# A change to a kernel

A Trainium2 kernel in raw Bass. Each change is traced through the code before it is run; then its result is given, and at the end why.

## The inputs

From the reference program:

~~~python
D_MODEL = 1024
BATCH = 1
SEQ = 512
DEPTH = 2
MEM_LEN = 256
GROUP_WIDTH = D_MODEL // 2
N_GROUPS = 4
MIX_WIDTH = N_GROUPS * GROUP_WIDTH
SWA_HEADS = 8
SWA_KV_HEADS = 2
SWA_HEAD_DIM = GROUP_WIDTH // SWA_HEADS
WINDOW = 128
REL_BUCKETS = 32
REL_MAX_DIST = 128
GDN_HEADS = 4
GDN_HEAD_DIM = GROUP_WIDTH // GDN_HEADS
GDN_CONV = 4
GDN_CHUNK = 64
MLA_HEADS = 4
MLA_NOPE_DIM = 128
MLA_ROPE_DIM = 64
MLA_V_DIM = GROUP_WIDTH // MLA_HEADS
MLA_Q_RANK = D_MODEL // 4
MLA_KV_RANK = D_MODEL // 8
ROPE_THETA = 10000.0
Q_BLOCK = 128
MEM_HEADS = 4
MEM_HEAD_DIM = GROUP_WIDTH // MEM_HEADS
RMS_EPS = 1e-6
NEG_INF = -1e30
IN_SPLITS = (
    SWA_HEADS * SWA_HEAD_DIM,
    SWA_KV_HEADS * SWA_HEAD_DIM,
    SWA_KV_HEADS * SWA_HEAD_DIM,
    GROUP_WIDTH,
    3 * GROUP_WIDTH,
    GDN_HEADS,
    GDN_HEADS,
    GROUP_WIDTH,
    MLA_Q_RANK,
    MLA_KV_RANK,
    MLA_ROPE_DIM,
    GROUP_WIDTH,
    MEM_HEADS * MEM_HEAD_DIM,
    GROUP_WIDTH,
)
D_IN = sum(IN_SPLITS)
~~~

The reference program's inputs, by name, type and shape:

~~~text
x: float32 [1, 512, 1024]
mem: float32 [1, 256, 1024]
positions: int32 [1, 512]
rel_bias: float32 [32, 8]
norm_pre: float32 [2, 1024]
norm_post: float32 [2, 1024]
w_in: float32 [2, 1024, 5320]
attn_sinks: float32 [2, 8]
gdn_conv_w: float32 [2, 4, 1536]
gdn_a_log: float32 [2, 4]
gdn_dt_bias: float32 [2, 4]
gdn_norm: float32 [2, 128]
mla_q_norm: float32 [2, 256]
mla_kv_norm: float32 [2, 128]
mla_w_uq: float32 [2, 256, 768]
mla_w_ukv: float32 [2, 128, 1024]
mem_norm: float32 [2, 1024]
mem_w_kv: float32 [2, 1024, 1024]
w_out: float32 [2, 2048, 1024]
~~~

## The kernel

This version passes the check below. Parts that the changes do not touch are left out, as marked.

~~~python
from contextlib import ExitStack
import itertools
import math
import numpy as np
import concourse.bass as bass
from concourse import mybir
F32 = mybir.dt.float32
F32R = mybir.dt.float32r
BF16 = mybir.dt.bfloat16
I32 = mybir.dt.int32
ALU = mybir.AluOpType
ACT = mybir.ActivationFunctionType
AX = mybir.AxisListType
P = 128
S, D, DEPTH, MEM = 512, 1024, 2, 256
T = S // P
KD = D // P
GW = D // 2
NH = 4
SWA_H, SWA_D = 8, 64
NOPE, ROPE = 128, 64
BUCKETS, MAX_DIST = 32, 128
CH = 64
LEVELS = 6
EPS = 1e-6
NEG = -1e30
BANKS = 8
FB = 512
CONV = 4
OFF = {}
# ... lines 31 to 36 left out
D_IN = _at
CONST_AT = {}
def constants():
    i = np.arange(P)
    same = (i[:, None] // CH) == (i[None, :] // CH)
    cols = []
    def put(name, a):
        CONST_AT[name] = (sum(c.shape[1] for c in cols), a.shape[1])
        cols.append(np.asarray(a, np.float32))
# ... lines 46 to 56 left out
    inv_freq = np.float32(1.0) / np.power(np.float32(10000.0), np.arange(0, ROPE, 2, dtype=np.float32) / ROPE)
    put("inv_freq", inv_freq[i % 32][:, None])
    put("rope_sign", np.where(i % 64 < 32, -1.0, 1.0)[:, None])
    half = BUCKETS // 2
# ... lines 61 to 65 left out
CONSTS = constants()
WC = KD * P
RAW_SLOTS, SPLIT_SLOTS = 4, 2
OUT_K = list(range(12, 16)) + list(range(4, 8)) + list(range(8, 12)) + list(range(0, 4))
MIX_SLOTS = 4
GATES = [f"{g}.{j}" for g in ("d_z", "b_z", "c_z", "a_z") for j in range(4)]
MIX_AT = {f"{g}.{j}": 4 * n + j for n, g in enumerate(("a_z", "b_z", "c_z", "d_z")) for j in range(4)}
UNITS = [("D", h, tp, 2, MEM) for h in range(NH) for tp in range(2)]
# ... lines 74 to 76 left out
GROUPS = [("D", h) for h in range(NH)] + [("C", h) for h in range(NH)] + [("A", blk) for blk in range(T)]
GROUP_OF = [GROUPS.index(u[:2]) for u in UNITS]
FIRST_UNIT = [GROUP_OF.index(g) for g in range(len(GROUPS))]
LAST_UNIT = [max(i for i, x in enumerate(GROUP_OF) if x == g) for g in range(len(GROUPS))]
A_UNITS = [i for i, u in enumerate(UNITS) if u[0] == "A"]
LN_EXP = "natural_log_exp_and_others"
SCALE = {"D": float(P) ** -0.5, "C": float(NOPE + ROPE) ** -0.5, "A": 1.0}
def attention(units, fillers=()):
    steps, fillers = [], list(fillers)
# ... lines 86 to 100 left out
def mixed(*runs):
    return [x for row in itertools.zip_longest(*runs) for x in row if x is not None]
STEPS = mixed([("proj", f"mk.{h}") for h in range(NH)], [("xt", t) for t in range(T)])
# ... lines 104 to 132 left out
CHUNKS, CHUNK_USER = [], {}
# ... lines 134 to 177 left out
TASKS = [t for s in STEPS for t in tasks_of(s)]
TASK_AT = {name: i for i, (name, _) in enumerate(TASKS)}
assert len(TASK_AT) == len(TASKS)
PARTIAL = [s for s in STEPS if s in [("mv", c) for c in range(3)] + [("out", n) for n in range(15)]]
def nth(kind, i):
    return [x for k, x in STEPS if k == kind].index(i) + 1
def freed(i):
    who = TASKS[i][1]
    return who, sum(w == who for _, w in TASKS[:i + 1])
# ... lines 187 to 196 left out
        elif kind in ("l2", "qg", "delta_out", "c_norm"):
            uses.append((f"{kind}{i}", "th"))
    return uses
TH = th_uses()
TH_AT = {name: i for i, (name, _) in enumerate(TH)}
def sq_uses():
    uses = []
    for kind, i in STEPS:
        if kind == "square":
            group, j = i
            uses.append((f"sq {group}{j}", f"cn{j // 2}" if group == "c" else f"{group}{j}"))
    return uses
SQ = sq_uses()
SQ_AT = {name: i for i, (name, _) in enumerate(SQ)}
N_PARAM_ROWS = KD + KD + 2 + 1 + 1 + 12 * CONV
PRE, MEMN, CQN, CKVN, GDNN, CONVW = 0, KD, 2 * KD, 2 * KD + 2, 2 * KD + 3, 2 * KD + 4
class Memory:
    def __init__(self, nc, ctx):
        def sb(name, shape, dt=F32):
            return ctx.enter_context(nc.sbuf_tensor(name, shape, dt))
        self.consts = sb("consts", [P, CONSTS.shape[1]])
# ... lines 218 to 224 left out
        self.cosT = sb("cosT", [P, S])
        self.sinT = sb("sinT", [P, S])
        self.pad = sb("pad", [P, 2, S + 4])
        self.th = sb("th", [P, 2, S])
        self.sq = sb("sq", [P, 2, S])
        self.prow = sb("param_rows", [N_PARAM_ROWS, P])
        self.pcol = sb("param_cols", [P, N_PARAM_ROWS])
# ... lines 232 to 236 left out
        self.mem_hi, self.mem_lo = (self.h_lo[:, 4 * i:4 * i + 4, :].rearrange("p k s -> p (k s)").rearrange(
            "p (k c) -> p k c", k=KD) for i in range(2))
        self.ps = ctx.enter_context(nc.psum_tensor("ps", [P, BANKS, FB], F32))
        self._sem = lambda name: ctx.enter_context(nc.semaphore(name))
    def view(self, at, *shape):
        n = int(np.prod(shape))
        v = self.arena[:, at:at + n]
        if len(shape) == 2:
            v = v.rearrange("p (a b) -> p a b", b=shape[1])
        elif len(shape) == 3:
            v = v.rearrange("p (a b c) -> p a b c", b=shape[1], c=shape[2])
        return v
    def const(self, name):
        at, n = CONST_AT[name]
        return self.consts[:, at:at + n]
def heads(ap):
    return ap.rearrange("p (h c) -> p h c", h=NH)
def pieces(w, l, name, slot):
    def weights(src):
        return w[src][bass.ds(l, 1)]
    group, j = (name.split(".") + ["0"])[:2]
    j = int(j)
    n = 8 if name == "ab" else P
    grid = slot[:, 0:KD * n].rearrange("p (k c) -> p k c", k=KD)
    def cols(c0, n, at, src="w_in"):
        return grid[:, :, at:at + n], weights(src)[:, :, c0:c0 + n].rearrange("a (k p) c -> p (a k) c", p=P)
    if group == "mk":
        return [cols(j * P, P, 0, "mem_w_kv")]
    if group == "mv":
        return [(slot.rearrange("p (k c) -> p k c", k=2),
                 weights("mem_w_kv")[:, 2 * j * P:2 * (j + 1) * P, GW:2 * GW].rearrange("a (k p) c -> p (a k) c", p=P))]
    if group == "ckv":
        return [cols(OFF["c_kv"], P, 0)]
    if group == "kr":
        return [cols(OFF["c_kr"], ROPE, ROPE * i) for i in range(2)]
    if group == "krs":
        return [cols(OFF["c_kr"] + 32 * (1 - i % 2), 32, 32 * i) for i in range(4)]
    if group in ("ak", "av", "ab"):
        return [cols(OFF[{"ak": "a_k", "av": "a_v", "ab": "b_ab"}[group]], n, 0)]
    if group in ("a_q", "a_z"):
        return [cols(OFF[group] + 256 * half + 64 * j, 64, 64 * half) for half in range(2)]
    if group == "out":
        k = OUT_K[j]
        if k < 4:
            return [(slot[64 * half:64 * half + 64, :],
                     weights("w_out")[:, 256 * half + 64 * k:256 * half + 64 * k + 64, :].rearrange("a p c -> (a p) c"))
                    for half in range(2)]
        return [(slot, weights("w_out")[:, k * P:(k + 1) * P, :].rearrange("a p c -> (a p) c"))]
    return [cols(OFF[group] + j * P, P, 0)]
def load_rows(eng, m, w, l, sem):
    for name, at, n in (("norm_pre", PRE, KD), ("mem_norm", MEMN, KD), ("mla_q_norm", CQN, 2), ("mla_kv_norm", CKVN, 1),
                        ("gdn_norm", GDNN, 1)):
        eng.dma_start(m.prow[at:at + n, :], w[name][bass.ds(l, 1)].rearrange("a (k p) -> (a k) p", p=P)).then_inc(sem, 16)
    eng.dma_start(m.prow[CONVW:CONVW + 12 * CONV, :],
                  w["gdn_conv_w"][bass.ds(l, 1)].rearrange("a t (j p) -> (a t j) p", p=P)).then_inc(sem, 16)
def load_scalars(eng, m, w, l, sem):
    for dst, name in ((m.alog, "gdn_a_log"), (m.dtb, "gdn_dt_bias"), (m.sink, "attn_sinks")):
        eng.dma_start(dst, w[name][bass.ds(l, 1)].partition_broadcast(P).rearrange("p a c -> p (a c)")).then_inc(sem, 16)
def prologue(nc, m, w, ctx, args, bias_dram, mem_dram):
    x, mem, positions, rel_bias, consts = args
    sem = m._sem
    s_const, s_x, s_mem, s_pos, s_rb, s_bias_out = (sem(n) for n in (
        "const_in", "x_in", "mem_in", "pos_in", "rb_in", "bias_out"))
    s_rows, s_scal, s_chunk, s_hi, s_rest, s_memhi = (sem(n) for n in (
        "pro_rows_in", "pro_scalars_in", "pro_chunks_in", "pro_w_rounded", "pro_w_split", "pro_mem_rounded"))
    s_pcol, s_gained, s_memout = sem("pro_cols_ready"), sem("pro_mem_gained"), sem("mem_out")
    s_chain, s_stat, s_mact, s_xs, s_steps, s_fill, s_free, s_trig, s_tab, s_sel, s_delta, s_zero, s_posf = (sem(n) for n in (
        "pro_chain", "mem_sums", "mem_rstd", "mem_scaled", "steps_ready", "pro_filled", "pro_freed",
        "angles_ready", "trig_ready", "masked", "delta_ready", "rb_zero", "posf_ready"))
    SLAB = 64
    PER = 16
    steps = [m.arena[:, 4096 * b:4096 * (b + 1)].bitcast(BF16).rearrange("p (k q) -> p k q", q=P) for b in range(2)]
    stage = m.view(8192, 7, 8, P)
    memr = m.view(8192 + 7168, 2, D)
    hs = m.mix[:, 0:8, :].rearrange("p k s -> p (k s)")
    memT = m.mix[:, 8:12, :].rearrange("p k s -> p (k s)").rearrange("p (k c) -> p k c", k=KD)
    posi = hs[:, 0:512].bitcast(I32)
    posf = hs[:, 512:1024]
    wini = hs[:, 1024:1280].bitcast(I32)
    winf = hs[:, 1280:1536]
    ang, kk, red = hs[:, 1536:2048], hs[:, 2048:2560], hs[:, 2560:3072]
    ang2 = hs[:, 3072:3584]
    rb, rbp, dl, r1, r2 = (hs[:, 3584 + 8 * i:3592 + 8 * i] for i in range(5))
    parts = hs[:, 3640:3652].bitcast(BF16)
    mem_gained = m.mix[:, 12:16, :].rearrange("p k s -> p (k s)").rearrange("p (k c) -> p k c", k=KD)
    junk = m.sq[:, :, :].rearrange("p a s -> p (a s)")
    ss, lg, rs = m.small[:, 32:34], m.small[:, 34:36], m.small[:, 36:38]
    tasks = [("mem", mt, kh) for mt in range(2) for kh in range(2)]
    tasks += [("params",)]
    first = len(tasks)
    tasks += [("bias", sl, g, part) for sl in range(4) for g in range(1 if sl < 2 else 0, 4) for part in range(SLAB // PER)]
    with nc.Block() as block:
        @block.sync
        def _(sp):
            sp.dma_start(m.consts[:, :], consts[:, :]).then_inc(s_const, 16)
            sp.dma_start(memr, mem[0].rearrange("(t p) d -> p t d", p=P)).then_inc(s_mem, 16)
            sp.dma_start(posi, positions[0:1, :].partition_broadcast(P).rearrange("p a s -> p (a s)")).then_inc(s_pos, 16)
            for g in range(4):
                lo = max(g - 1, 0) * P
                n = P if g == 0 else 2 * P
                sp.dma_start(wini[32 * g:32 * g + 32, 2 * P - n:2 * P],
                             positions[0:1, lo:lo + n].partition_broadcast(32).rearrange("p a s -> p (a s)")).then_inc(s_pos, 16)
            sp.wait_ge(s_zero, 2)
            for g in range(4):
                sp.dma_start(rb[32 * g:32 * g + 32, :], rel_bias[:, :]).then_inc(s_rb, 16)
                sp.dma_start(rbp[32 * g + 1:32 * g + 32, :], rel_bias[0:BUCKETS - 1, :]).then_inc(s_rb, 16)
            load_rows(sp, m, w, 0, s_rows)
            for i in range(RAW_SLOTS):
                for dst, src in pieces(w, 0, CHUNKS[i], m.w_raw[:, i, :]):
                    sp.dma_start(dst, src).then_inc(s_chunk, 16)
            load_scalars(sp, m, w, 0, s_scal)
            sp.dma_start(m.x[:, :, :], x[0].rearrange("(t p) d -> p t d", p=P)).then_inc(s_x, 16)
            sp.wait_ge(s_free, first - 1)
            sp.dma_start(mem_dram[:, :, :], memT).then_inc(s_memout, 16)
            sp.wait_ge(s_memout, 16)
            sp.wait_ge(s_scal, 3 * 16)
        @block.gpsimd
        def _(pool):
            pool.memset(rbp, 0.0).then_inc(s_zero, 1)
            pool.memset(m.pad[:, :, 0:CONV - 1], 0.0).then_inc(s_zero, 1)
            for i in range(SPLIT_SLOTS):
                pool.wait_ge(s_hi, i + 1)
                pool.tensor_tensor(m.w_lo[:, i, :], m.w_raw[:, i, :], m.w_hi[:, i, :], ALU.subtract).then_inc(s_rest, 1)
            last = {}
            for i, (_, sl, g, part) in enumerate(tasks[first:]):
                last[(sl // 2, g)] = i
            n = 0
            for half in range(2):
                for g in range(1 - half, 4):
                    pool.wait_ge(s_free, first + last[(half, g)] + 1)
                    v = stage[:, 2 * g + half - 1, :, :]
                    if half == 0:
                        pool.affine_select(out=v, in_=v, pattern=[[0, 8], [1, P]], compare_op=ALU.is_gt, fill=NEG,
                                           base=0, channel_multiplier=-1).then_inc(s_sel, 1)
                    else:
                        pool.affine_select(out=v, in_=v, pattern=[[0, 8], [-1, P]], compare_op=ALU.is_ge, fill=NEG,
                                           base=0, channel_multiplier=1).then_inc(s_sel, 1)
                    n += 1
                    pool.wait_ge(s_sel, n)
                    pool.dma_start(bias_dram[g, :, :, half * P:(half + 1) * P], v).then_inc(s_bias_out, 16)
            pool.wait_ge(s_bias_out, 16 * n)
        @block.scalar
        def _(act):
            act.wait_ge(s_mem, 16)
            for t in range(2):
                act.activation(junk, memr[:, t, :], ACT.Square, accum_out=ss[:, t:t + 1]).then_inc(s_stat, 1)
                act.wait_ge(s_stat, t + 1)
            act.wait_ge(s_const, 16)
            act.activation(lg, ss, ACT.Ln, scale=1.0 / D, bias=m.const("eps")).then_inc(s_stat, 1)
            act.wait_ge(s_stat, 3)
            act.activation(rs, lg, ACT.Exp, scale=-0.5).then_inc(s_mact, 1)
            act.wait_ge(s_trig, 1)
            act.activation(m.cosT[:, :], ang2, ACT.Sin).then_inc(s_tab, 1)
            act.wait_ge(s_trig, 2)
            act.activation(m.sinT[:, :], ang, ACT.Sin).then_inc(s_tab, 1)
            act.wait_ge(s_chunk, RAW_SLOTS * 16)
            for i in range(SPLIT_SLOTS):
                act.activation(m.w_hi[:, i, :], m.w_raw[:, i, :], ACT.Copy).then_inc(s_hi, 1)
            act.wait_ge(s_x, 16)
            for t in range(T):
                act.activation(junk, m.x[:, t, :], ACT.Square, accum_out=m.ss[:, t:t + 1]).then_inc(s_stat, 1)
                act.wait_ge(s_stat, 4 + t)
            act.activation(m.lg, m.ss, ACT.Ln, scale=1.0 / D, bias=m.const("eps")).then_inc(s_stat, 1)
            act.wait_ge(s_stat, 4 + T)
            act.activation(m.rstd, m.lg, ACT.Exp, scale=-0.5).then_inc(s_stat, 1)
            act.wait_ge(s_fill, first)
            act.activation(m.pcol[:, :], m.ps[:, first - 1, 0:N_PARAM_ROWS], ACT.Copy).then_inc(s_pcol, 1)
            act.wait_ge(s_gained, 1)
            act.activation(m.mem_hi, mem_gained, ACT.Copy).then_inc(s_memhi, 1)
        @block.vector
        def _(dve):
            chain = [0]
            def link(ins):
                chain[0] += 1
                ins.then_inc(s_chain, 1)
                dve.wait_ge(s_chain, chain[0])
            dve.wait_ge(s_pos, 80)
            dve.wait_ge(s_const, 16)
            link(dve.tensor_copy(winf[:, P:2 * P], wini[:, P:2 * P]))
            for g in range(1, 4):
                link(dve.tensor_copy(winf[32 * g:32 * g + 32, 0:P], wini[32 * g:32 * g + 32, 0:P]))
# ... lines 418 to 421 left out
            link(dve.tensor_copy(parts[:, 8:16], r1))
            link(dve.tensor_tensor(r2, r1, parts[:, 8:16], ALU.subtract))
            dve.tensor_copy(parts[:, 16:24], r2).then_inc(s_delta, 1)
            def make_steps(sl):
                if sl >= 2:
                    done = [i for i, t in enumerate(tasks) if t[:2] == ("bias", sl - 2)]
                    dve.wait_ge(s_fill, done[-1] + 1)
                lo = 32 if sl < 2 else 0
                for a in ((32, 64), (64, 128)) if lo else ((0, 128),):
                    ins = dve.scalar_tensor_tensor(
                        out=steps[sl % 2][a[0]:a[1], :, :],
                        in0=winf[a[0]:a[1], SLAB * sl:SLAB * (sl + 1)].unsqueeze(2).to_broadcast([a[1] - a[0], SLAB, P]),
                        scalar=m.const("bucket_least")[a[0]:a[1], :],
                        in1=winf[a[0]:a[1], P:2 * P].unsqueeze(1).to_broadcast([a[1] - a[0], SLAB, P]),
                        op0=ALU.add, op1=ALU.is_le)
                ins.then_inc(s_steps, 1)
            make_steps(0)
            link(dve.tensor_copy(posf, posi))
            link(dve.tensor_scalar(red, posf, m.const("inv_freq"), None, ALU.mult))
            magic = float(1.5 * 2 ** 23)
            c1 = 6.28125
            c2 = float((np.array(np.float32(2 * math.pi - c1)).view(np.int32) & np.int32(-4096)).view(np.float32))
            c3 = float(np.float32(2 * math.pi - c1 - c2))
            for i, (dst, turn) in enumerate(((ang2, 0.25), (ang, 0.0))):
                link(dve.tensor_scalar(kk, red, float(1 / (2 * math.pi)), turn, ALU.mult, ALU.add))
                link(dve.tensor_scalar(kk, kk, magic, None, ALU.add))
                link(dve.tensor_scalar(kk, kk, magic, None, ALU.subtract))
                link(dve.scalar_tensor_tensor(out=dst, in0=kk, scalar=-c1, in1=red, op0=ALU.mult, op1=ALU.add))
                link(dve.scalar_tensor_tensor(out=dst, in0=kk, scalar=-c2, in1=dst, op0=ALU.mult, op1=ALU.add))
                link(dve.scalar_tensor_tensor(out=dst, in0=kk, scalar=-c3, in1=dst, op0=ALU.mult, op1=ALU.add))
                link(dve.tensor_scalar(dst, dst, turn * 2 * math.pi, 3.1415925, ALU.add, ALU.min))
                dve.tensor_scalar(dst, dst, -3.1415925, None, ALU.max).then_inc(s_trig, 1)
            dve.wait_ge(s_tab, 2)
            link(dve.tensor_scalar(m.sinT[:, :], m.sinT[:, :], m.const("rope_sign"), None, ALU.mult))
            dve.wait_ge(s_mact, 1)
            for t in range(2):
                dve.tensor_scalar(memr[:, t, :], memr[:, t, :], rs[:, t:t + 1], None, ALU.mult).then_inc(s_xs, 1)
            made = 1
            for i, task in enumerate(tasks):
                bank = m.ps[:, i % BANKS, :]
                if task[0] == "mem":
                    _, mt, kh = task
                    dve.wait_ge(s_fill, i + 1)
                    dve.tensor_copy(memT[:, 4 * kh:4 * kh + 4, mt * P:(mt + 1) * P],
                                    bank.rearrange("p (k c) -> p k c", k=4)).then_inc(s_free, 1)
                    continue
                if task[0] == "params":
                    dve.wait_ge(s_pcol, 1)
                    gain = m.pcol[:, MEMN:MEMN + KD].unsqueeze(2).to_broadcast([P, KD, MEM])
                    dve.wait_ge(s_free, i)
                    dve.tensor_tensor(mem_gained, memT, gain, ALU.mult).then_inc(s_gained, 1)
                    dve.wait_ge(s_memhi, 1)
                    dve.tensor_tensor(m.mem_lo, mem_gained, m.mem_hi, ALU.subtract).then_inc(s_free, 1)
                    continue
                _, sl, g, part = task
                if made == sl + 1 and made < 4:
                    make_steps(made)
                    made += 1
                dve.wait_ge(s_fill, i + 1)
                k0 = (sl % 2) * SLAB + part * PER
                dve.tensor_reduce(stage[:, 2 * g + sl // 2 - 1, :, k0:k0 + PER].rearrange("p h k -> p k h"),
                                  bank[:, 0:PER * 24].rearrange("p (k s h) -> p k h s", s=3, h=8),
                                  AX.X, ALU.add).then_inc(s_free, 1)
        @block.tensor
        def _(pe):
            pe.wait_ge(s_const, 16)
            for i, task in enumerate(tasks):
                bank = m.ps[:, i % BANKS, :]
                if i >= BANKS:
                    pe.wait_ge(s_free, i - BANKS + 1)
                if task[0] == "mem":
                    _, mt, kh = task
                    pe.wait_ge(s_xs, mt + 1)
                    for k in range(4):
                        last = pe.transpose(bank[:, k * P:(k + 1) * P], memr[:, mt, (4 * kh + k) * P:(4 * kh + k + 1) * P],
                                            m.const("ident"))
                    last.then_inc(s_fill, 1)
                    continue
                if task[0] == "params":
                    pe.wait_ge(s_rows, 6 * 16)
                    pe.transpose(bank[:, 0:N_PARAM_ROWS], m.prow[:, :],
                                 m.const("ident")[0:N_PARAM_ROWS, 0:N_PARAM_ROWS]).then_inc(s_fill, 1)
                    continue
                _, sl, g, part = task
                if i == first:
                    pe.wait_ge(s_delta, 1)
                pe.wait_ge(s_steps, sl + 1)
                for k in range(PER):
                    last = pe.matmul(bank[:, 24 * k:24 * (k + 1)], steps[sl % 2][32 * g:32 * g + 32, part * PER + k, :],
                                     parts[32 * g:32 * g + 32, 0:24], start=True, stop=True)
                last.then_inc(s_fill, 1)
def layer(nc, m, l, w, bias_dram, mem_dram, layer_sems):
# ... lines 514 to 517 left out
     s_bt, s_sol0, s_mixB, s_cq0, s_rope, s_xfin, s_ysum, s_yadd, s_y) = layer_sems
    xs = m.view(0, T, D)
    junk = m.arena[:, 4096:5120]
    memT = m.view(5120, KD, MEM)
    mem_hi, mem_lo = m.mem_hi, m.mem_lo
# ... lines 523 to 529 left out
    LT = m.view(12288, T, NH * P)
    BT = m.view(14336, T, NH * P)
# ... lines 532 to 551 left out
    bias = m.h_lo[:, :, :].rearrange("p k s -> p (k s)").bitcast(F32).rearrange("p (b h c) -> p b h c", b=2, h=8)
# ... lines 553 to 563 left out
    def th4(ap):
        return ap.rearrange("p (t h) -> p t h", t=T)
    def weights(name):
        return w[name][bass.ds(l, 1)]
    def done(name):
        who, n = freed(TASK_AT[name])
        return (s_act if who == "A" else s_dve), n
    def filled(name):
        return s_fill, TASK_AT[name] + 1
    def th_free(i):
        name, by = TH[i - 2]
        return done(name) if by == "bank" else used(name)
    def used(name):
        return s_thused, sum(by == "th" for _, by in TH[:TH_AT[name] + 1])
    def bank(name):
        return m.ps[:, TASK_AT[name] % BANKS, :]
    def segments(u):
        _, _, _, n, width = UNITS[u]
        return n, width
    def stats(row, u):
        return m.stat[:, row, 2 * u:2 * u + UNITS[u][3]]
    def mix_ready(n):
        k = OUT_K[n]
        if 4 <= k < 8:
            return s_mixB, k - 3
        return done({0: f"pv{len(GROUPS) - 1}", 2: f"pv{k - 4}", 3: f"pv{k - 12}"}[k // 4])
    def prob_of(u):
        return (prob_d if UNITS[u][0] == "D" else prob_ca)[:, u % 2, :]
    def user_done(chunk):
        step = CHUNK_USER[chunk]
        if chunk == "out.15":
            return filled("y3.1")
        if step in PARTIAL:
            return s_part, PARTIAL.index(step) + 1
        name = {"kr": "ropek", "krs": "ropesk"}.get(chunk) or tasks_of(step)[-1][0]
        return filled(name)
    n_chunks = len(CHUNKS)
    n_pieces = [len(pieces(w, 0, c, m.w_raw[:, 0, :])) for c in CHUNKS + CHUNKS[:RAW_SLOTS]]
    def wait_arrived(eng, i):
        if i >= RAW_SLOTS:
            eng.wait_ge(s_slot[i % RAW_SLOTS], 16 * sum(n_pieces[i % RAW_SLOTS + RAW_SLOTS:i + 1:RAW_SLOTS]))
    def wait_split(eng, i):
        if i >= SPLIT_SLOTS:
            eng.wait_ge(s_split, i - SPLIT_SLOTS + 1)
    def slots(i):
        n = KD * 8 if CHUNKS[i % n_chunks] == "ab" else WC
        return m.w_raw[:, i % RAW_SLOTS, 0:n], m.w_hi[:, i % SPLIT_SLOTS, 0:n], m.w_lo[:, i % SPLIT_SLOTS, 0:n]
    def chunks_behind(step):
        return [i + SPLIT_SLOTS for i, c in enumerate(CHUNKS) if CHUNK_USER[c] == step]
    def w_parts(chunk):
        i, n = CHUNKS.index(chunk), 8 if chunk == "ab" else P
        return [x[:, i % SPLIT_SLOTS, 0:KD * n].rearrange("p (k c) -> p k c", k=KD) for x in (m.w_hi, m.w_lo)]
    with nc.Block() as block:
        @block.sync
        def _(sp):
            for i in range(RAW_SLOTS, n_chunks + RAW_SLOTS):
                wait_split(sp, i - RAW_SLOTS)
                for dst, src in pieces(w, l if i < n_chunks else following, CHUNKS[i % n_chunks], m.w_raw[:, i % RAW_SLOTS, :]):
                    sp.dma_start(dst, src).then_inc(s_slot[i % RAW_SLOTS], 16)
                if i == 2 * RAW_SLOTS:
                    load_rows(sp, m, w, following, s_par)
                if i == CHUNKS.index("out.7"):
                    sp.wait_ge(*done(f"pv{len(GROUPS) - 1}"))
                    sp.dma_start(memT, mem_dram[:, :, :]).then_inc(s_mem, 16)
                    load_scalars(sp, m, w, following, s_scalars)
            sp.wait_ge(s_scalars, 3 * 16)
            for i in range(n_chunks, n_chunks + RAW_SLOTS):
                wait_arrived(sp, i)
        @block.gpsimd
        def _(pool):
            def rest(i):
                raw, hi, lo = slots(i)
                pool.wait_ge(s_hi, i - SPLIT_SLOTS + 1)
                pool.tensor_tensor(lo, raw, hi, ALU.subtract).then_inc(s_split, 1)
            for kind, i in STEPS:
                for c in chunks_behind((kind, i)):
                    rest(c)
                if kind == "solve_a":
                    lv, t = i
                    pool.wait_ge(*done(f"br{t}"))
                    if lv:
                        pool.wait_ge(*filled(f"p{(lv - 1, t)}"))
                    if lv == 1:
                        pool.wait_ge(s_sol0, t + 1)
                    pool.tensor_tensor(heads(BT[:, t, :]), heads(LT[:, t, :]),
                                       m.const(f"level{lv}").unsqueeze(1).to_broadcast([P, NH, P]), ALU.mult).then_inc(s_bt, 1)
# ... lines 650 to 652 left out
            def open_bank(name):
                i = TASK_AT[name]
                if i >= BANKS:
                    who, n = freed(i - BANKS)
                    pe.wait_ge(s_act if who == "A" else s_dve, n)
                return bank(name)
            def passes(chunk, other_hi, other_lo, before_lo=None):
                hi, lo = w_parts(chunk)
                wait_split(pe, CHUNKS.index(chunk))
                yield hi, other_hi
                yield lo, other_hi
                if before_lo:
                    pe.wait_ge(*before_lo)
                yield hi, other_lo
            def project(out, chunk, rhs_hi, rhs_lo, before_lo=None):
                n = 0
                for wt, rhs in passes(chunk, rhs_hi, rhs_lo, before_lo):
                    for k in range(KD):
                        last = pe.matmul(out, wt[:, k, :], rhs[:, k, :], start=(n == 0), stop=(n == 3 * KD - 1))
                        n += 1
                return last
# ... lines 674 to 960 left out
            def link(ins):
                chain[0] += 1
                ins.then_inc(s_actc, 1)
                act.wait_ge(s_actc, chain[0])
            eps = m.const("eps")
            def tanh_half(src, name, first_wait):
                at = TH_AT[name]
                act.wait_ge(*first_wait)
                if at >= 2:
                    act.wait_ge(*th_free(at))
                act.activation(m.th[:, at % 2, :], src, ACT.Tanh, scale=0.5).then_inc(s_th, 1)
# ... lines 972 to 986 left out
            def inv_root(task, name, scale):
                at = TH_AT[name]
                act.wait_ge(*filled(task))
                act.wait_ge(*th_free(at))
                act.activation(m.th[:, at % 2, :], bank(task), ACT.Ln, scale=scale, bias=eps).then_inc(s_act, 1)
                act.wait_ge(*done(task))
                act.activation(m.th[:, at % 2, :], m.th[:, at % 2, :], ACT.Exp, scale=-0.5).then_inc(s_th, 1)
            def load_uq():
                act.dma_start(uq, weights("mla_w_uq").rearrange("a (k p) c -> p (a k) c", p=P)).then_inc(s_uq, 16)
                for k in range(2):
                    src = weights("mla_w_uq")[:, k * P:(k + 1) * P, :].rearrange("a p (h c) -> p (a h) c", h=NH)
                    swapped, plain = (x[:, k, :, :].rearrange("p b c -> p (b c)").rearrange("p (h c) -> p h c", h=NH) for x in (uqs, uqr))
                    for half in range(2):
                        c0 = NOPE + 32 * (1 - half)
                        act.dma_start(swapped[:, :, 32 * half:32 * half + 32], src[:, :, c0:c0 + 32]).then_inc(s_uq, 16)
                    act.dma_start(plain, src[:, :, NOPE:NOPE + ROPE]).then_inc(s_uq, 16)
                act.dma_start(ukv.rearrange("p h c -> p (h c)"), weights("mla_w_ukv").rearrange("a p c -> p (a c)")).then_inc(s_uq, 16)
            def load_bias(blk):
                lo = P if blk == 0 else 0
                act.dma_start(bias[:, blk % 2, :, lo:2 * P], bias_dram[blk, :, :, lo:2 * P]).then_inc(s_bias[blk % 2], 16)
            def copy(task, dst, src, scale=1.0):
                act.wait_ge(*filled(task))
                act.activation(dst, src, ACT.Copy, scale=scale).then_inc(s_act, 1)
            def round_chunk(i):
                raw, hi, _ = slots(i)
                wait_arrived(act, i)
                act.wait_ge(*user_done(CHUNKS[i - SPLIT_SLOTS]))
                act.activation(hi, raw, ACT.Copy).then_inc(s_hi, 1)
# ... lines 1015 to 1183 left out
            def link(ins):
                chain[0] += 1
                ins.then_inc(s_dvec, 1)
                dve.wait_ge(s_dvec, chain[0])
            def th(name):
                at = TH_AT[name]
                if name.startswith("qg"):
                    dve.wait_ge(*done(f"gq{name[2:]}"))
                else:
                    dve.wait_ge(s_th, sum(not x.startswith("qg") for x, _ in TH[:at + 1]))
                return m.th[:, at % 2, :]
            def col(i):
                return m.pcol[:, i:i + 1]
            def over_free(cols, n=P):
                return cols.unsqueeze(2).to_broadcast([P, cols.shape[1], n])
            def silu2(j):
                dve.wait_ge(s_taps, j + 1)
                t = th(f"conv{j}")
                dve.scalar_tensor_tensor(out=qkvT[:, j, :], in0=t, scalar=1.0, in1=qkvT[:, j, :],
                                         op0=ALU.add, op1=ALU.mult).then_inc(s_thused, 1)
            def l2_scale(j):
                t = th(f"l2{j}")
                dve.scalar_tensor_tensor(out=qkvT[:, j, :], in0=qkvT[:, j, :], scalar=0.5 * (float(P) ** -0.5 if j < 4 else 1.0),
                                         in1=t, op0=ALU.mult, op1=ALU.mult).then_inc(s_thused, 1)
            def delta_gate(h):
                t = th(f"delta_out{h}")
                dve.scalar_tensor_tensor(out=oT[:, h, :], in0=oT[:, h, :], scalar=col(GDNN), in1=t,
                                         op0=ALU.mult, op1=ALU.mult).then_inc(s_thused, 1)
                dve.wait_ge(*used(f"delta_out{h}"))
                dve.wait_ge(*done(f"gate b_z.{h}"))
                dve.scalar_tensor_tensor(out=m.mix[:, 4 + h, :], in0=oT[:, h, :], scalar=0.5, in1=m.mix[:, 4 + h, :],
                                         op0=ALU.mult, op1=ALU.mult).then_inc(s_mixB, 1)
# ... lines 1216 to 1426 left out
LAYER_SEMS = ["bank_filled", "freed_by_act", "freed_by_dve", "chunk_in0", "chunk_in1", "chunk_in2", "chunk_in3", "w_rounded", "w_split",
# ... lines 1428 to 1433 left out
def program(nc, ins, out):
    with ExitStack() as ctx:
        m = Memory(nc, ctx)
        bias_dram = nc.dram_tensor("swa_bias", (T, P, SWA_H, 2 * P), F32, kind="Internal").ap()
# ... lines 1438 to 1441 left out
        mem_dram = nc.dram_tensor("mem_normed", (P, KD, MEM), F32, kind="Internal").ap()
# ... lines 1443 to 1447 left out
                def _(pool):
                    for s in sems:
                        pool.sem_clear(s)
# ... lines 1451 to 1453 left out
            def _(sp):
                sp.dma_start(out[0].rearrange("(t p) d -> p t d", p=P), m.x[:, :, :]).then_inc(s_out, 16)
                sp.wait_ge(s_out, 16)
_INS = ["x", "mem", "positions", "rel_bias", "norm_pre", "norm_post", "w_in", "attn_sinks", "gdn_conv_w", "gdn_a_log",
        "gdn_dt_bias", "gdn_norm", "mla_q_norm", "mla_kv_norm", "mla_w_uq", "mla_w_ukv", "mem_norm", "mem_w_kv", "w_out"]
def kernel(**inputs):
# ... lines 1460 to 1465 left out
    for name in _INS:
        a = _np.ascontiguousarray(inputs[name])
        arrays[f"in_{name}"] = a
        args[name] = nc.dram_tensor(f"in_{name}", a.shape, _mybir.dt.from_np(a.dtype), kind="ExternalInput").ap()
    arrays["in_consts"] = CONSTS
    args["consts"] = nc.dram_tensor("in_consts", CONSTS.shape, _mybir.dt.float32, kind="ExternalInput").ap()
    out = nc.dram_tensor("out", (1, S, D), _mybir.dt.float32, kind="ExternalOutput").ap()
# ... lines 1473 to 1476 left out
~~~

## The check

Each version is built for the chip and then run in the instruction-level simulator with its race detector on. The run must end, and the outputs must be finite and agree with the reference within bounds. A version can fail by a data race, a semaphore race, a deadlock, NaN or inf, wrong values, a read of memory that it has not written, or a refusal by the build. The simulator fills memory that was never written with NaN and refuses most reads of bytes that still belong to an earlier tile.

## Change 1, to the kernel above

~~~diff
--- before.py
+++ after.py
@@ -299,7 +299,8 @@
         "const_in", "x_in", "mem_in", "pos_in", "rb_in", "bias_out"))
     s_rows, s_scal, s_chunk, s_hi, s_rest, s_memhi = (sem(n) for n in (
         "pro_rows_in", "pro_scalars_in", "pro_chunks_in", "pro_w_rounded", "pro_w_split", "pro_mem_rounded"))
-    s_pcol, s_gained, s_memout = sem("pro_cols_ready"), sem("pro_mem_gained"), sem("mem_out")
+    s_free_act, s_gained, s_memout, s_quads, s_rope = (sem(n) for n in (
+        "pro_freed_by_act", "pro_mem_gained", "mem_out", "masked_quarters", "pro_rope_chain"))
     s_chain, s_stat, s_mact, s_xs, s_steps, s_fill, s_free, s_trig, s_tab, s_sel, s_delta, s_zero, s_posf = (sem(n) for n in (
         "pro_chain", "mem_sums", "mem_rstd", "mem_scaled", "steps_ready", "pro_filled", "pro_freed",
         "angles_ready", "trig_ready", "masked", "delta_ready", "rb_zero", "posf_ready"))
@@ -316,54 +317,93 @@
     winf = hs[:, 1280:1536]
     ang, kk, red = hs[:, 1536:2048], hs[:, 2048:2560], hs[:, 2560:3072]
     ang2 = hs[:, 3072:3584]
+    prod = m.th[:, 0, :]
     rb, rbp, dl, r1, r2 = (hs[:, 3584 + 8 * i:3592 + 8 * i] for i in range(5))
     parts = hs[:, 3640:3652].bitcast(BF16)
     mem_gained = m.mix[:, 12:16, :].rearrange("p k s -> p (k s)").rearrange("p (k c) -> p k c", k=KD)
     junk = m.sq[:, :, :].rearrange("p a s -> p (a s)")
     ss, lg, rs = m.small[:, 32:34], m.small[:, 34:36], m.small[:, 36:38]
-    tasks = [("mem", mt, kh) for mt in range(2) for kh in range(2)]
-    tasks += [("params",)]
-    first = len(tasks)
-    tasks += [("bias", sl, g, part) for sl in range(4) for g in range(1 if sl < 2 else 0, 4) for part in range(SLAB // PER)]
+    queries = [slice(0, 64), slice(0, P), slice(0, P), slice(64, P)]
+    bias_tasks = [("bias", sl, g, part) for sl in range(4) for g in range(1 if sl < 2 else 0, 4) for part in range(SLAB // PER)]
+    n0 = sum(t[1] == 0 for t in bias_tasks)
+    tasks = bias_tasks[:n0] + [("mem", mt, kh) for mt in range(2) for kh in range(2)] + [("params",)] + bias_tasks[n0:]
+    n_halves = 7
+    def freed(i):
+        bias = tasks[i][0] == "bias"
+        return s_free if bias else s_free_act, sum((t[0] == "bias") == bias for t in tasks[:i + 1])
     with nc.Block() as block:
         @block.sync
         def _(sp):
-            sp.dma_start(m.consts[:, :], consts[:, :]).then_inc(s_const, 16)
-            sp.dma_start(memr, mem[0].rearrange("(t p) d -> p t d", p=P)).then_inc(s_mem, 16)
-            sp.dma_start(posi, positions[0:1, :].partition_broadcast(P).rearrange("p a s -> p (a s)")).then_inc(s_pos, 16)
             for g in range(4):
                 lo = max(g - 1, 0) * P
                 n = P if g == 0 else 2 * P
                 sp.dma_start(wini[32 * g:32 * g + 32, 2 * P - n:2 * P],
                              positions[0:1, lo:lo + n].partition_broadcast(32).rearrange("p a s -> p (a s)")).then_inc(s_pos, 16)
-            sp.wait_ge(s_zero, 2)
+            sp.dma_start(posi, positions[0:1, :].partition_broadcast(P).rearrange("p a s -> p (a s)")).then_inc(s_pos, 16)
+            sp.wait_ge(s_zero, 1)
             for g in range(4):
                 sp.dma_start(rb[32 * g:32 * g + 32, :], rel_bias[:, :]).then_inc(s_rb, 16)
                 sp.dma_start(rbp[32 * g + 1:32 * g + 32, :], rel_bias[0:BUCKETS - 1, :]).then_inc(s_rb, 16)
+            sp.dma_start(m.consts[:, :], consts[:, :]).then_inc(s_const, 16)
+            sp.dma_start(memr, mem[0].rearrange("(t p) d -> p t d", p=P)).then_inc(s_mem, 16)
             load_rows(sp, m, w, 0, s_rows)
             for i in range(RAW_SLOTS):
                 for dst, src in pieces(w, 0, CHUNKS[i], m.w_raw[:, i, :]):
                     sp.dma_start(dst, src).then_inc(s_chunk, 16)
+            sp.dma_start(m.x[:, :, :], x[0].rearrange("(t p) d -> p t d", p=P)).then_inc(s_x, 16)
             load_scalars(sp, m, w, 0, s_scal)
-            sp.dma_start(m.x[:, :, :], x[0].rearrange("(t p) d -> p t d", p=P)).then_inc(s_x, 16)
-            sp.wait_ge(s_free, first - 1)
+            sp.wait_ge(s_free_act, 4)
             sp.dma_start(mem_dram[:, :, :], memT).then_inc(s_memout, 16)
+            n = 0
+            for half in range(2):
+                for g in range(1 - half, 4):
+                    n += 1
+                    sp.wait_ge(s_sel, n)
+                    sp.dma_start(bias_dram[g, :, :, half * P:(half + 1) * P], stage[:, 2 * g + half - 1, :, :]).then_inc(s_bias_out, 16)
+            sp.wait_ge(s_scal, 3 * 16)
+            sp.wait_ge(s_chunk, RAW_SLOTS * 16)
             sp.wait_ge(s_memout, 16)
-            sp.wait_ge(s_scal, 3 * 16)
+            sp.wait_ge(s_bias_out, 16 * n_halves)
         @block.gpsimd
         def _(pool):
             pool.memset(rbp, 0.0).then_inc(s_zero, 1)
             pool.memset(m.pad[:, :, 0:CONV - 1], 0.0).then_inc(s_zero, 1)
+            pool.memset(stage[:, 1::2, :, 0:64], 0.0).then_inc(s_quads, 1)
+            pool.memset(stage[:, 0::2, :, 64:P], 0.0).then_inc(s_quads, 1)
+            n_links = [0]
+            def link(ins):
+                n_links[0] += 1
+                ins.then_inc(s_rope, 1)
+                pool.wait_ge(s_rope, n_links[0])
+            pool.wait_ge(s_pos, 80)
+            pool.wait_ge(s_const, 16)
+            link(pool.tensor_copy(posf, posi))
+            link(pool.tensor_scalar(red, posf, m.const("inv_freq"), None, ALU.mult))
+            magic = float(1.5 * 2 ** 23)
+            c1 = 6.28125
+            c2 = float((np.array(np.float32(2 * math.pi - c1)).view(np.int32) & np.int32(-4096)).view(np.float32))
+            c3 = float(np.float32(2 * math.pi - c1 - c2))
+            for i, (dst, turn) in enumerate(((ang2, 0.25), (ang, 0.0))):
+                link(pool.tensor_scalar(kk, red, float(1 / (2 * math.pi)), turn, ALU.mult, ALU.add))
+                link(pool.tensor_scalar(kk, kk, magic, None, ALU.add))
+                link(pool.tensor_scalar(kk, kk, magic, None, ALU.subtract))
+                for c, src in ((c1, red), (c2, dst), (c3, dst)):
+                    link(pool.tensor_scalar(prod, kk, c, None, ALU.mult))
+                    link(pool.tensor_tensor(dst, src, prod, ALU.subtract))
+                link(pool.tensor_scalar(dst, dst, turn * 2 * math.pi, 3.1415925, ALU.add, ALU.min))
+                pool.tensor_scalar(dst, dst, -3.1415925, None, ALU.max).then_inc(s_trig, 1)
             for i in range(SPLIT_SLOTS):
                 pool.wait_ge(s_hi, i + 1)
                 pool.tensor_tensor(m.w_lo[:, i, :], m.w_raw[:, i, :], m.w_hi[:, i, :], ALU.subtract).then_inc(s_rest, 1)
-            last = {}
-            for i, (_, sl, g, part) in enumerate(tasks[first:]):
-                last[(sl // 2, g)] = i
-            n = 0
+            pool.wait_ge(s_memhi, 1)
+            pool.tensor_tensor(m.mem_lo, mem_gained, m.mem_hi, ALU.subtract).then_inc(s_rest, 1)
+            pool.wait_ge(s_tab, 2)
+            pool.tensor_scalar(m.sinT[:, :], m.sinT[:, :], m.const("rope_sign"), None, ALU.mult).then_inc(s_rest, 1)
+            pool.wait_ge(s_quads, 2)
             for half in range(2):
                 for g in range(1 - half, 4):
-                    pool.wait_ge(s_free, first + last[(half, g)] + 1)
+                    last = max(i for i, t in enumerate(tasks) if t[0] == "bias" and t[1] // 2 == half and t[2] == g)
+                    pool.wait_ge(*freed(last))
                     v = stage[:, 2 * g + half - 1, :, :]
                     if half == 0:
                         pool.affine_select(out=v, in_=v, pattern=[[0, 8], [1, P]], compare_op=ALU.is_gt, fill=NEG,
@@ -371,10 +411,6 @@
                     else:
                         pool.affine_select(out=v, in_=v, pattern=[[0, 8], [-1, P]], compare_op=ALU.is_ge, fill=NEG,
                                            base=0, channel_multiplier=1).then_inc(s_sel, 1)
-                    n += 1
-                    pool.wait_ge(s_sel, n)
-                    pool.dma_start(bias_dram[g, :, :, half * P:(half + 1) * P], v).then_inc(s_bias_out, 16)
-            pool.wait_ge(s_bias_out, 16 * n)
         @block.scalar
         def _(act):
             act.wait_ge(s_mem, 16)
@@ -385,10 +421,6 @@
             act.activation(lg, ss, ACT.Ln, scale=1.0 / D, bias=m.const("eps")).then_inc(s_stat, 1)
             act.wait_ge(s_stat, 3)
             act.activation(rs, lg, ACT.Exp, scale=-0.5).then_inc(s_mact, 1)
-            act.wait_ge(s_trig, 1)
-            act.activation(m.cosT[:, :], ang2, ACT.Sin).then_inc(s_tab, 1)
-            act.wait_ge(s_trig, 2)
-            act.activation(m.sinT[:, :], ang, ACT.Sin).then_inc(s_tab, 1)
             act.wait_ge(s_chunk, RAW_SLOTS * 16)
             for i in range(SPLIT_SLOTS):
                 act.activation(m.w_hi[:, i, :], m.w_raw[:, i, :], ACT.Copy).then_inc(s_hi, 1)
@@ -399,10 +431,22 @@
             act.activation(m.lg, m.ss, ACT.Ln, scale=1.0 / D, bias=m.const("eps")).then_inc(s_stat, 1)
             act.wait_ge(s_stat, 4 + T)
             act.activation(m.rstd, m.lg, ACT.Exp, scale=-0.5).then_inc(s_stat, 1)
-            act.wait_ge(s_fill, first)
-            act.activation(m.pcol[:, :], m.ps[:, first - 1, 0:N_PARAM_ROWS], ACT.Copy).then_inc(s_pcol, 1)
+            for i, task in enumerate(tasks):
+                bank = m.ps[:, i % BANKS, :]
+                if task[0] == "mem":
+                    _, mt, kh = task
+                    act.wait_ge(s_fill, i + 1)
+                    act.activation(memT[:, 4 * kh:4 * kh + 4, mt * P:(mt + 1) * P],
+                                   bank.rearrange("p (k c) -> p k c", k=4), ACT.Copy).then_inc(s_free_act, 1)
+                elif task[0] == "params":
+                    act.wait_ge(s_fill, i + 1)
+                    act.activation(m.pcol[:, :], bank[:, 0:N_PARAM_ROWS], ACT.Copy).then_inc(s_free_act, 1)
             act.wait_ge(s_gained, 1)
             act.activation(m.mem_hi, mem_gained, ACT.Copy).then_inc(s_memhi, 1)
+            act.wait_ge(s_trig, 1)
+            act.activation(m.cosT[:, :], ang2, ACT.Sin).then_inc(s_tab, 1)
+            act.wait_ge(s_trig, 2)
+            act.activation(m.sinT[:, :], ang, ACT.Sin).then_inc(s_tab, 1)
         @block.vector
         def _(dve):
             chain = [0]
@@ -411,7 +455,6 @@
                 ins.then_inc(s_chain, 1)
                 dve.wait_ge(s_chain, chain[0])
             dve.wait_ge(s_pos, 80)
-            dve.wait_ge(s_const, 16)
             link(dve.tensor_copy(winf[:, P:2 * P], wini[:, P:2 * P]))
             for g in range(1, 4):
                 link(dve.tensor_copy(winf[32 * g:32 * g + 32, 0:P], wini[32 * g:32 * g + 32, 0:P]))
@@ -422,73 +465,52 @@
             link(dve.tensor_copy(parts[:, 8:16], r1))
             link(dve.tensor_tensor(r2, r1, parts[:, 8:16], ALU.subtract))
             dve.tensor_copy(parts[:, 16:24], r2).then_inc(s_delta, 1)
+            dve.wait_ge(s_const, 16)
             def make_steps(sl):
                 if sl >= 2:
                     done = [i for i, t in enumerate(tasks) if t[:2] == ("bias", sl - 2)]
                     dve.wait_ge(s_fill, done[-1] + 1)
+                q = queries[sl]
                 lo = 32 if sl < 2 else 0
                 for a in ((32, 64), (64, 128)) if lo else ((0, 128),):
                     ins = dve.scalar_tensor_tensor(
-                        out=steps[sl % 2][a[0]:a[1], :, :],
-                        in0=winf[a[0]:a[1], SLAB * sl:SLAB * (sl + 1)].unsqueeze(2).to_broadcast([a[1] - a[0], SLAB, P]),
+                        out=steps[sl % 2][a[0]:a[1], :, q],
+                        in0=winf[a[0]:a[1], SLAB * sl:SLAB * (sl + 1)].unsqueeze(2).to_broadcast([a[1] - a[0], SLAB, q.stop - q.start]),
                         scalar=m.const("bucket_least")[a[0]:a[1], :],
-                        in1=winf[a[0]:a[1], P:2 * P].unsqueeze(1).to_broadcast([a[1] - a[0], SLAB, P]),
+                        in1=winf[a[0]:a[1], P + q.start:P + q.stop].unsqueeze(1).to_broadcast([a[1] - a[0], SLAB, q.stop - q.start]),
                         op0=ALU.add, op1=ALU.is_le)
                 ins.then_inc(s_steps, 1)
             make_steps(0)
-            link(dve.tensor_copy(posf, posi))
-            link(dve.tensor_scalar(red, posf, m.const("inv_freq"), None, ALU.mult))
-            magic = float(1.5 * 2 ** 23)
-            c1 = 6.28125
-            c2 = float((np.array(np.float32(2 * math.pi - c1)).view(np.int32) & np.int32(-4096)).view(np.float32))
-            c3 = float(np.float32(2 * math.pi - c1 - c2))
-            for i, (dst, turn) in enumerate(((ang2, 0.25), (ang, 0.0))):
-                link(dve.tensor_scalar(kk, red, float(1 / (2 * math.pi)), turn, ALU.mult, ALU.add))
-                link(dve.tensor_scalar(kk, kk, magic, None, ALU.add))
-                link(dve.tensor_scalar(kk, kk, magic, None, ALU.subtract))
-                link(dve.scalar_tensor_tensor(out=dst, in0=kk, scalar=-c1, in1=red, op0=ALU.mult, op1=ALU.add))
-                link(dve.scalar_tensor_tensor(out=dst, in0=kk, scalar=-c2, in1=dst, op0=ALU.mult, op1=ALU.add))
-                link(dve.scalar_tensor_tensor(out=dst, in0=kk, scalar=-c3, in1=dst, op0=ALU.mult, op1=ALU.add))
-                link(dve.tensor_scalar(dst, dst, turn * 2 * math.pi, 3.1415925, ALU.add, ALU.min))
-                dve.tensor_scalar(dst, dst, -3.1415925, None, ALU.max).then_inc(s_trig, 1)
-            dve.wait_ge(s_tab, 2)
-            link(dve.tensor_scalar(m.sinT[:, :], m.sinT[:, :], m.const("rope_sign"), None, ALU.mult))
             dve.wait_ge(s_mact, 1)
             for t in range(2):
                 dve.tensor_scalar(memr[:, t, :], memr[:, t, :], rs[:, t:t + 1], None, ALU.mult).then_inc(s_xs, 1)
-            made = 1
+            make_steps(1)
+            made = 2
+            dve.wait_ge(s_quads, 2)
             for i, task in enumerate(tasks):
                 bank = m.ps[:, i % BANKS, :]
-                if task[0] == "mem":
-                    _, mt, kh = task
+                if task[0] == "params":
+                    dve.wait_ge(*freed(i))
+                    gain = m.pcol[:, MEMN:MEMN + KD].unsqueeze(2).to_broadcast([P, KD, MEM])
+                    dve.tensor_tensor(mem_gained, memT, gain, ALU.mult).then_inc(s_gained, 1)
+                elif task[0] == "bias":
+                    _, sl, g, part = task
+                    if made == sl + 1 and made < 4:
+                        make_steps(made)
+                        made += 1
                     dve.wait_ge(s_fill, i + 1)
-                    dve.tensor_copy(memT[:, 4 * kh:4 * kh + 4, mt * P:(mt + 1) * P],
-                                    bank.rearrange("p (k c) -> p k c", k=4)).then_inc(s_free, 1)
-                    continue
-                if task[0] == "params":
-                    dve.wait_ge(s_pcol, 1)
-                    gain = m.pcol[:, MEMN:MEMN + KD].unsqueeze(2).to_broadcast([P, KD, MEM])
-                    dve.wait_ge(s_free, i)
-                    dve.tensor_tensor(mem_gained, memT, gain, ALU.mult).then_inc(s_gained, 1)
-                    dve.wait_ge(s_memhi, 1)
-                    dve.tensor_tensor(m.mem_lo, mem_gained, m.mem_hi, ALU.subtract).then_inc(s_free, 1)
-                    continue
-                _, sl, g, part = task
-                if made == sl + 1 and made < 4:
-                    make_steps(made)
-                    made += 1
-                dve.wait_ge(s_fill, i + 1)
-                k0 = (sl % 2) * SLAB + part * PER
-                dve.tensor_reduce(stage[:, 2 * g + sl // 2 - 1, :, k0:k0 + PER].rearrange("p h k -> p k h"),
-                                  bank[:, 0:PER * 24].rearrange("p (k s h) -> p k h s", s=3, h=8),
-                                  AX.X, ALU.add).then_inc(s_free, 1)
+                    q = queries[sl]
+                    k0 = (sl % 2) * SLAB + part * PER
+                    dve.tensor_reduce(stage[q, 2 * g + sl // 2 - 1, :, k0:k0 + PER].rearrange("p h k -> p k h"),
+                                      bank[q, 0:PER * 24].rearrange("p (k s h) -> p k h s", s=3, h=8),
+                                      AX.X, ALU.add).then_inc(s_free, 1)
         @block.tensor
         def _(pe):
             pe.wait_ge(s_const, 16)
             for i, task in enumerate(tasks):
                 bank = m.ps[:, i % BANKS, :]
                 if i >= BANKS:
-                    pe.wait_ge(s_free, i - BANKS + 1)
+                    pe.wait_ge(*freed(i - BANKS))
                 if task[0] == "mem":
                     _, mt, kh = task
                     pe.wait_ge(s_xs, mt + 1)
@@ -503,11 +525,12 @@
                                  m.const("ident")[0:N_PARAM_ROWS, 0:N_PARAM_ROWS]).then_inc(s_fill, 1)
                     continue
                 _, sl, g, part = task
-                if i == first:
+                q = queries[sl]
+                if i == 0:
                     pe.wait_ge(s_delta, 1)
                 pe.wait_ge(s_steps, sl + 1)
                 for k in range(PER):
-                    last = pe.matmul(bank[:, 24 * k:24 * (k + 1)], steps[sl % 2][32 * g:32 * g + 32, part * PER + k, :],
+                    last = pe.matmul(bank[q, 24 * k:24 * (k + 1)], steps[sl % 2][32 * g:32 * g + 32, part * PER + k, q],
                                      parts[32 * g:32 * g + 32, 0:24], start=True, stop=True)
                 last.then_inc(s_fill, 1)
 def layer(nc, m, l, w, bias_dram, mem_dram, layer_sems):
~~~

### Trace

1. The diff, in order.
 - Semaphores: `s_pcol` goes; `s_free_act`, `s_quads` and `s_rope` come.
 - Names: `prod = m.th[:, 0, :]`, `queries`, a new `tasks` order, `n_halves = 7`, a local `freed(i)`.
 - sync: DMAs reordered, `s_zero` wait 2 → 1, mem store gated by `s_free_act`, bias stores moved here, waits at the end.
 - gpsimd: two memsets of `stage`, the rope-angle chain, `mem_lo`, the `sinT` sign; the DMAs are removed.
 - scalar: mem and params banks evacuated here; Sin moved to the end.
 - vector: `s_const` wait later, `make_steps` restricted to `q`, rope and mem evacuation removed, reduces on `bank[q]`.
 - tensor: waits through `freed`, matmuls on `q`.

2. Task numbering. `bias_tasks` has 3·4 for sl 0, 3·4 for sl 1, 4·4 each for sl 2 and 3, so 56. `n0 = 12`. Tasks 0–11 are sl 0, 12–15 mem, 16 params, 17–28 sl 1, 29–44 sl 2, 45–60 sl 3. `freed(4)` = (s_free, 5), `freed(12)` = (s_free_act, 1), `freed(16)` = (s_free_act, 5), `freed(17)` = (s_free, 13). `s_free` is incremented only by the DVE reduces and `s_free_act` only by the five ACT evacuations, so the counts match their increments.

3. Banks. Task 12 uses bank 4 and waits `freed(4)`; task 16 uses bank 0 and waits `freed(8)`; task 20 uses bank 4 and waits `s_free_act` 1; task 24 uses bank 0 and waits `s_free_act` 5; task 60 uses bank 4 and waits `freed(52)`. Each reader waits `s_fill` i+1. Can ACT and DVE touch one bank together? Each task has one evacuating engine, and the next task on that bank is written only after its `freed`. No bank conflict appears.

4. Deadlock among PE, DVE and ACT. DVE reduces 0–11, then waits `s_free_act` 5 at params. ACT reaches its loop after `s_chunk`, `s_x` and `s_mem`, all issued by SP before its first wait on ACT. It then needs `s_fill` 13 to 17, for which PE needs `freed(4)` to `freed(8)` (s_free 5 to 9, given by DVE before params), `s_xs` 2 (before DVE's loop) and `s_rows` 96. So the params wait is met. ACT then waits `s_gained`, which DVE gives next.

5. Pool in the ring. Pool's rope chain needs only `s_pos` 80 and `s_const`. SP's only earlier wait is `s_zero` 1, from Pool's first memset. Next come `s_hi` (ACT before its loop), `s_memhi` (after `s_gained`) and `s_tab` 2, for which ACT needs `s_trig`, already given by Pool. DVE needs only `s_quads` 2 from Pool, incremented near its start. The ring is open.

6. Does `sp.wait_ge(s_zero, 1)` allow the second memset to meet it early? Both increments are Pool's. The Trainium skill's GPSIMD page says an instruction completes when all eight cores signal, and each core takes its queue in order, so the `pad` memset cannot complete before the `rbp` memset. The lowered wait still covers `rbp`. `pad` is outside SP's use, and later Pool results that SP waits for follow it.

7. `make_steps`. Slabs 0 and 1 are made before the loop (steps[0], steps[1]). At task 17, `made == 2 == sl + 1`, so slab 2 is made after `s_fill` 12, when all slab 0 matmuls have finished reading steps[0]. At task 29 slab 3 is made after `s_fill` 29. DVE has already reduced 17–28, and PE's task 28 needs only `freed(20)`. `s_steps` reaches 4. PE waits 1, 2, 3, 4.

8. Are unmade step columns read? Slab 0 writes columns 0:64 and the matmul takes `q = slice(0, 64)`; slab 3 writes and reads 64:128. Shapes: `in0` and `in1` both become [n, 64, 64] for those slabs and [n, 64, 128] otherwise. DVE operands all start at the same partition (32, 64 or 0), so no quadrant mix arises.

9. The matmul with a half output: stationary [32, 64] at partition 32g, moving [32, 24], output 64 partitions from 0 or 64. The start partitions are multiples of 32 and name the row and column tile, as the tensor-engine page of the Trainium skill requires. Different row tiles of one tiling mode may not write one bank and quadrant at once: one bank gets one `g` per task, and reuse waits for evacuation. Each column group has its own `start=True`, with nothing accumulated, so clearing the bank's bits does no harm.

10. Which `stage` bytes are left? `2 * g + half - 1` gives 1, 3, 5 for half 0 and 0, 2, 4, 6 for half 1. Slab 0 reduces only queries 0:64 for keys 0:64; queries 64:128 there hold zero from `stage[:, 1::2, :, 0:64]`. The select keeps k − q > 0, and k ≤ 63 with q ≥ 64 is always filled with NEG. Slab 3 leaves queries 0:64 for keys 64:128, zeroed by `stage[:, 0::2, :, 64:P]`; the select keeps q − k ≥ 0, false there. Skipped entries therefore do not alter the bias. DVE's `s_quads` 2 orders the memsets before its reduces, and Pool waits it too before selecting.

11. Select and store. Pool waits `freed(last)`: for half 0, g = 1, the last is slab 1, part 3, task 20, count 16; half 1, g = 3 is task 60, count 56. SP waits `s_sel` n, one engine's ordered increments, and the buffers are distinct. Seven stores give 112 = 16·`n_halves`, and SP waits for that.

12. Rope on Pool. `posf`, `red`, `kk`, `ang`, `ang2` are disjoint parts of `hs`, and `prod` is in `m.th`, which no other printed prologue line touches. Every dependent step goes through `link`, which waits for completion. `kk*c` then `src - prod` replaces `kk*(-c) + src`; the short mantissas of c1 and c2 keep those products exact for small turns, so the angle is unchanged beyond rounding. The final `max` is not linked, but the next instructions write `kk`, not `dst`; ACT waits `s_trig` before reading. All operands are SBUF, so Pool may take them.

13. Does DVE use consts before its later `s_const` wait? The visible lines up to `s_delta` use `winf`, `wini`, `parts`, `r1` and `r2` only. Lines 418 to 421 between them are left out and are not guessed at; `bucket_least` is read after the wait.

14. mem path. ACT writes `memT` and `pcol`; DVE waits count 5 before the gain multiply; SP stores `memT` at count 4, ACT's in-order fourth. ACT rounds `mem_hi` after `s_gained`; Pool subtracts after `s_memhi`, so it is ordered behind the DVE write too. Pool signs `sinT` after `s_tab` 2.

15. End of block: the mem DVE waits removed were `s_pcol`, `s_memhi`, `s_tab`, and their consumers moved with them. SP ends on `s_scal`, `s_chunk`, `s_memout`, `s_bias_out`; the last of these follows Pool's last select, hence `mem_lo` and `sinT` in its queue. Two more semaphores in total are added, though the layer list is partly unseen.

16. Weighing: no fault is found. The riskiest new access is the reduce and select over `stage` with half the queries skipped, closed by the two memsets, `s_quads`, and the select directions. What remains is builder acceptance of the 32×64 matmul tile and the Pool forms. The forecast is that the version passes.

Verdict before the run: it passes the check (chance of passing: 85 in 100).

### Result

The version passed the check.

## Why change 1 passed

A near version failed with a data race:

~~~text
RaceCondition: Serialization hazard (Pool instruction with Q7 core 4 writing SBUF partitions 64-79 then Pool instruction with Q7 core 0 writing SBUF partitions 64-79): the earlier instruction is Pool instruction #6 and engine Pool is only synchronized with Pool instructions through #4 when the current instruction issues; two Q7 cores both reading, or both writing, the same 16 SBUF partitions at the same time can corrupt data and hang the Pool engine (seen on trn2 hardware). Make the Pool engine wait for the earlier instruction's completion before it issues the current one.
Earlier instruction:
[cut]
~~~

From that version to this one:

~~~diff
--- before.py
+++ after.py
@@ -369,6 +369,6 @@
             pool.memset(rbp, 0.0).then_inc(s_zero, 1)
             pool.memset(m.pad[:, :, 0:CONV - 1], 0.0).then_inc(s_zero, 1)
-            pool.memset(stage[64:P, 1::2, :, 0:64], 0.0).then_inc(s_quads, 1)
-            pool.memset(stage[0:64, 0::2, :, 64:P], 0.0).then_inc(s_quads, 1)
+            pool.memset(stage[:, 1::2, :, 0:64], 0.0).then_inc(s_quads, 1)
+            pool.memset(stage[:, 0::2, :, 64:P], 0.0).then_inc(s_quads, 1)
             n_links = [0]
             def link(ins):
@@ -487,4 +487,5 @@
             make_steps(1)
             made = 2
+            dve.wait_ge(s_quads, 2)
             for i, task in enumerate(tasks):
                 bank = m.ps[:, i % BANKS, :]
~~~

The most easily broken place is the run of Pool memsets issued without a wait. All now start at partition 0: `pool.memset(rbp, 0.0)`, the `m.pad` memset, `stage[:, 1::2, :, 0:64]` and `stage[:, 0::2, :, 64:P]`. Each Q7 core then keeps the same 16 partitions throughout, and takes its own share in order.

The near version wrote `stage[64:P, 1::2, :, 0:64]`. Cores are counted from the operand's start partition, so core 0 wrote 64-79 there, while in a full-height memset core 4 does. The message names that: core 4, then core 0, both writing 64-79. The later instruction is the `stage[64:P, ...]` memset; the earlier is likely the `m.pad` memset, since the cut text does not name it. The bytes differ; the rule, stated by the message, concerns two cores on the same 16 partitions. The Trainium skill adds that consecutive Pool instructions are no barrier between cores.

Full height has a price: the memset now covers `stage[0:64, 1::2, :, 0:64]`, which DVE's slab 0 reduces write (likewise the other memset and slab 3). `dve.wait_ge(s_quads, 2)` before the loop orders that. Full height without this wait is not run.

On a chip. No chip run of this version is shown, and a pass in the simulator leaves that open.

The trace in hindsight. Step 10 carried the forecast: the zeroed regions, the select directions and DVE's `s_quads` wait. Step 6 used per-core queue order but never asked whether the Pool operands share a start partition, the point that separates the near version; it is only half reached.

Step 15 is false: "The mem DVE waits removed were `s_pcol`, `s_memhi`, `s_tab`" omits `dve.wait_ge(s_free, i)` and the mem branch's `s_fill` wait, and `s_tab` guarded `sinT`. Its "their consumers moved with them" is false for `s_pcol`: the gain multiply that reads `m.pcol` stays on DVE, behind `dve.wait_ge(*freed(i))`. Step 7 is false: task 28 "needs only `freed(20)`", yet PE also waits `s_steps` 2, already met.

Steps 5 (what DVE needs from Pool) and 13 rest partly on the left-out lines 418 to 421. The pass settles, for the check, step 16's doubt about the builder accepting the half-width matmul and the Pool forms.

To carry over. When Pool instructions are added without a wait between them, compare the start partitions of their operands: a different start gives the same 16 partitions to a different Q7 core. When a memset is widened to align the starts, check which other engine now shares its bytes.
